# A change to a kernel

A Trainium2 kernel in raw Bass. Each change is traced through the code before it is run; then its result is given, and at the end why.

## The inputs

From the reference program:

~~~python
D_MODEL = 1024
BATCH = 1
SEQ = 512
DEPTH = 2
DEC_BATCH = 8
DEC_SEQ = 8
PAST_LEN = 2048
PAGE_SIZE = 128
N_A = DEPTH // 2
N_B = DEPTH - N_A
MEM_W = D_MODEL // 4
H_MEM = 4
MEM_HD = MEM_W // H_MEM
N_MEM = 256
RET_HD = 128
H_RET = (D_MODEL - MEM_W) // RET_HD
RET_W = H_RET * RET_HD
RET_CHUNK = 128
V_HD = 128
H_MLA = (D_MODEL - MEM_W) // V_HD
MLA_W = H_MLA * V_HD
Q_LORA = 384
KV_LORA = 256
NOPE = 128
ROPE = 64
Q_BLOCK = 128
D_FF = 4 * D_MODEL
ROPE_BASE = 10000.0
EPS = 1e-6
kernel_name = 'yoco_retention_mla_memory_decoder_step'
F32 = jnp.float32
~~~

The reference program's inputs, by name, type and shape:

~~~text
x_prompt: float32 [1, 512, 1024]
x_sample: float32 [8, 8, 1024]
mem_prompt: float32 [1, 256, 1024]
state_ret: float32 [1, 8, 6, 128, 128]
cache_mla: float32 [160, 128, 320]
cache_mem_k: float32 [2, 8, 256, 4, 64]
cache_mem_v: float32 [2, 8, 256, 4, 64]
page_table: int32 [8, 16]
a_norm1: float32 [1, 1024]
a_w_in: float32 [1, 1024, 3328]
a_w_out: float32 [1, 1024, 1024]
b_norm1: float32 [1, 1024]
b_w_in: float32 [1, 1024, 640]
b_q_norm: float32 [1, 384]
b_w_qb: float32 [1, 384, 1152]
b_w_out: float32 [1, 1024, 1024]
kv_norm: float32 [1024]
w_dkv: float32 [1024, 320]
kv_a_norm: float32 [256]
w_uk: float32 [6, 256, 128]
w_uv: float32 [6, 256, 128]
mem_norm: float32 [2, 1024]
w_mem_k: float32 [2, 1024, 256]
w_mem_v: float32 [2, 1024, 256]
mlp_norm: float32 [2, 1024]
w_up: float32 [2, 1024, 4096]
w_down: float32 [2, 4096, 1024]
final_norm: float32 [1024]
~~~

## The kernel

This version passes the check below. Parts that the changes do not touch are left out, as marked.

~~~python
from contextlib import ExitStack
import numpy as np
import concourse.bass as bass
from concourse import mybir
F32 = mybir.dt.float32
F32R = mybir.dt.float32r
I32 = mybir.dt.int32
ALU = mybir.AluOpType
ACT = mybir.ActivationFunctionType
AX = mybir.AxisListType.X
P = 128
D = 1024
KD = D // P
SEQ, NB, TS = 512, 8, 8
NS = NB * TS
ROWS = SEQ + NS
HALF = ROWS // 2
RT = SEQ // P
# ... lines 19 to 21 left out
H_MLA, Q_LORA, KV, NOPE, ROPE = 6, 384, 256, 128, 64
# ... lines 23 to 32 left out
MEM_UNITS = 2 * RT
# ... lines 34 to 39 left out
GROUP = 8
NGROUP = D_FF // (GROUP * P)
NEW = NS
CHUNK = 512
M_Q = 0
M_Z0 = M_Q + 2
M_MEM = M_Z0 + 4
M_Z = M_MEM + 4 * DEPTH - (M_MEM - M_Q)
M_OUT = [0, 0]
M_MLP = [0, 0]
M_OUT[0] = M_Z + 2 + 4 * H_RET
M_MLP[0] = M_OUT[0] + KD
# ... lines 52 to 54 left out
M_OUT[1] = M_QB + H_MLA + H_MLA // 2
M_MLP[1] = M_OUT[1] + KD
# ... lines 57 to 60 left out
LAP = 2 * GROUP
# ... lines 62 to 97 left out
def freed(n):
    return n - plain(max(0, min(n, M_OUT[1]) - M_QB))
X_BANK = [4, 6, 2, 4, 6, 4, 6, 4]
X_AFTER = {3: 0, 4: 1, 5: 3, 6: 4, 7: 5}
def m_z(h, part):
    return M_Z0 + part if h == 0 else M_Z + 2 + 4 * h + part
class Count:
# ... lines 105 to 111 left out
    def value(self):
        return self.n if self.i is None else self.i * self.lap + self.n
def at(pos, i, lap=LAP):
    return pos if i is None else i * lap + pos
def halves(ap):
    return ap.rearrange("p (a b) -> p a b", a=2)
def build(nc, t, o):
    with ExitStack() as ctx:
# ... lines 120 to 154 left out
        xsrow = take("xsrow", [NS, D])
        memrow = take("memrow", [P, 2, D])
# ... lines 157 to 190 left out
        qr = takeB("qr", [P, H_MLA // 2, ROWS])
# ... lines 192 to 244 left out
        ps = ctx.enter_context(nc.psum_tensor("ps", [P, 8, 512], F32))
# ... lines 246 to 248 left out
        mem_in, gain_in = sem("mem_in"), sem("gain_in")
        x_in = [sem(f"x_in{r}") for r in range(RT + 1)]
# ... lines 251 to 255 left out
        res_act = sem("res_act")
        memT_ready, memT_taken = sem("memT_ready"), sem("memT_taken")
        diag_ready, scale_taken = sem("diag_ready"), sem("scale_taken")
        x_hi, x_lo = sem("x_hi"), sem("x_lo")
# ... lines 260 to 282 left out
        qa_hi, qa_lo, qr_ready = sem("qa_hi"), sem("qa_lo"), sem("qr_ready")
# ... lines 284 to 299 left out
        for n in range(CHUNKS + 2):
            if n < CHUNKS:
                t_order += [("keys", n, u) for u in range(3)]
            if n % 4 == 1 and n < CHUNKS:
                t_order.append(("new", n // 4, 0))
            if n < CHUNKS:
                t_order += [("keys", n, u) for u in (3, 4)]
# ... lines 307 to 312 left out
        def t_done(what):
            kind, n, u = what
            if kind == "keys":
                return (l_keys_dve, n + 1) if u == 3 else (l_keys_act, 4 * n + min(u, 3) + 1)
            return {"new": l_new, "probs": l_probs, "back": l_back}[kind], n + 1
        def pair(b):
            return ps[:, b:b + 2, :].rearrange("p a b -> p (a b)")[:, 0:ROWS]
        def wcols(w, col, k=KD):
            return w[0:k * P, col:col + P].rearrange("(k p) n -> p k n", p=P)
        @block.sync
        def _(sp):
            def load(m, src, i=None, k=KD):
                if m >= NRAW or i is not None:
                    sp.wait_ge(wlo_ready, at(m - NRAW + 1, i))
                sp.dma_start(raw[:, m % NRAW, 0:k, :], src).then_inc(w_loaded[m % NRAW], 16)
# ... lines 328 to 336 stand in the diff
                        load(M_MEM + 4 * layer + 2 * which + j, wcols(w[layer], P * j))
            for h in range(1, H_RET):
                for part in range(4):
                    load(m_z(h, part), wcols(wa, RET_W * part + P * h))
            def out_and_mlp(layer, w_out):
                for j in range(KD):
                    load(M_OUT[layer] + j, wcols(w_out, P * j))
                m0 = M_MLP[layer]
                up, down = t["w_up"][layer], t["w_down"][layer]
                with sp.Fori(0, NGROUP) as i:
                    for j in range(GROUP):
                        load(m0 + j, up[:, bass.ds(i * (GROUP * P) + j * P, P)].rearrange("(k p) n -> p k n", p=P), i)
                    for j in range(KD):
                        load(m0 + GROUP + j, down[bass.ds(i * (GROUP * P), GROUP * P), P * j:P * j + P].rearrange("(k p) n -> p k n", p=P), i)
# ... lines 351 to 354 left out
            sp.wait_ge(wlo_ready, m - NRAW + 1)
            kr_w = t["w_dkv"][:, KV:CKR].rearrange("(k p) n -> p k n", p=P)
            for n in range(2):
                sp.dma_start(raw[:, m % NRAW, :, 64 * n:64 * n + 64], kr_w).then_inc(w_loaded[m % NRAW], 16)
            for j in range(5):
                load(M_BIN + j, wcols(t["b_w_in"][0], P * j))
            sp.wait_ge(acc_ready, M_KV + 3)
            sp.dma_start(table[:, :], t["page_table"].rearrange("(a b) n -> a (b n)", a=1)).then_inc(table_in, 16)
            sp.wait_ge(table_in, 16)
            def load_pages(n):
                for bb in range(2):
                    for g in range(4):
                        e = (2 * (n // 4) + bb) * NPAGES + 4 * (n % 4) + g
                        page = sp.value_load(table[0:1, e:e + 1], min_val=0, max_val=t["cache_mla"].shape[0] - 1)
                        sp.dma_start(pages[SLOT[n]][bb][:, g, :],
# ... lines 370 to 372 left out
            for n, j in enumerate(QB):
# ... lines 374 to 377 left out
                sp.wait_ge(wlo_ready, m - NRAW + 1)
                for a in range(2):
                    c = (NOPE + ROPE) * (2 * (j - H_MLA) + a) + NOPE
                    sp.dma_start(raw[:, m % NRAW, 0:3, 64 * a:64 * a + 64],
                                 wq[:, c:c + 64].rearrange("(k p) n -> p k n", p=P)).then_inc(w_loaded[m % NRAW], 16)
            sp.wait_ge(acc_ready, M_OUT[1])
            sp.wait_ge(wlo_ready, M_OUT[1])
            for n in range(1, CHUNKS):
                before = [x for x in range(n) if SLOT[x] == SLOT[n]]
                if before:
                    sp.wait_ge(l_pv, chunk_step(before[-1]) + 1)
                elif SLOT[n] == 4:
                    sp.wait_ge(out_dma, 16 * (2 * DEPTH + 2))
                    sp.wait_ge(u_sc, MEM_UNITS)
                load_pages(n)
            sp.wait_ge(l_pv, chunk_step(12) + 1)
            out_and_mlp(1, t["b_w_out"][0])
            for n in range(RT + 1):
                sp.wait_ge(y_row_dve, n + 1)
                dst = o["y_p"][0, P * n:P * n + P, :] if n < RT else o["y_s"].rearrange("b t d -> (b t) d")
                sp.dma_start(dst[:, 0:512], yrow[n][0:P if n < RT else NS, 0:512]).then_inc(y_out, 16)
            sp.wait_ge(y_out, 16 * (RT + 1))
            sp.wait_ge(y_out_act, 16 * (RT + 1))
# ... lines 401 to 406 left out
        def k_tiles(m):
            return 3 if M_QB <= m < M_OUT[1] else KD
        @block.gpsimd
        def _(pool):
# ... lines 411 to 413 left out
            pool.wait_ge(x_in[RT], 16)
            for dst, name in ((ropeC, "c_ropeC"), (ropeS, "c_ropeS")):
                pool.dma_start(dst[:, :], t[name]).then_inc(consts_in, 16)
            def sample_memory(layer):
                m = mem[layer]
                def keys(b):
                    if b >= 4:
                        pool.wait_ge(ms_tr, NB * layer + b - 3)
                    pool.dma_start(m["kc"][:, b % 4], t["cache_mem_k"][layer, b].rearrange("(r p) h d -> p r (h d)", p=P)).then_inc(ms_kc[b % 4], 16)
# ... lines 423 to 426 left out
                for b in range(4):
                    keys(b)
                for b in range(4):
                    values(b)
                for b in range(4, NB):
                    keys(b)
# ... lines 433 to 473 left out
        def _(pe):
            mm = pe.matmul
            def dense(m, hi, lo, n=HALF, i=None, ready=None, k=None, part=None, half=None, final=None):
                k = k or k_tiles(m)
                part = part or range(k)
                final = k - 1 if final is None else final
                if 0 in part and half != 1:
                    pe.wait_ge(wlo_ready, at(m + 1, i))
                    n_qb = m - 2 - M_QB
                    if i is None and 0 <= n_qb < len(QB) and QB[n_qb] < H_MLA:
                        pe.wait_ge(q_free, plain(n_qb + 1))
                    elif m >= 2 or i is not None:
                        pe.wait_ge(acc_free, at(freed(m - 1), i))
                s = m % NSPLIT
                cols = ((0, 0),) if n != HALF else ((0, 0), (1, HALF)) if half is None else ((half, HALF * half),)
                for kk in part:
                    if ready is not None:
# ... lines 491 to 496 left out
                    last.then_inc(left_ready if half == 0 else acc_ready, 1)
            def tiles(a):
                return lambda kk, col, n: a[:, kk, col:col + n]
            def stats(squares):
                pe.wait_ge(sq_used, squares)
                for c in range(2):
                    last = mm(ps[:, 4 + c, 0:HALF], ones[:, :], ss[:, HALF * c:HALF * c + HALF], start=True, stop=True)
                last.then_inc(ss_ps, 1)
            def warm(turns, bank):
                for _ in range(turns):
                    pe.transpose(ps[:, bank, 0:P], ident[:, :], ident[:, :])
            def x_turn(kk):
# ... lines 509 to 514 stand in the diff
                    if r < RT:
                        last = pe.transpose(ps[:, b, P * r:P * r + P], xrow[:, r, P * kk:P * kk + P], ident[:, :])
                    else:
                        last = pe.transpose(ps[:, b + 1, 0:NS], xsrow[:, P * kk:P * kk + P], ident[0:NS, 0:NS])
                last.then_inc(xT_ready, 1)
# ... lines 520 to 530 stand in the diff
            def memory_turn(n):
                if n == 0:
                    pe.wait_ge(mem_in, 16 * 2)
                    pe.wait_ge(x_lo, KD)
                elif n == 2:
                    pe.wait_ge(scale_taken, 1)
                for kk in range(2):
                    for r in range(2):
                        last = pe.transpose(ps[:, 4 + n, 256 * kk + P * r:256 * kk + P * r + P],
                                            memrow[:, r, P * (2 * n + kk):P * (2 * n + kk) + P], ident[:, :])
                last.then_inc(memT_ready, 1)
            def memory_scales():
                pe.wait_ge(diag_ready, 2)
# ... lines 544 to 683 left out
            def z_tile(h, part, middle=None, u=None):
                for ks in (range(KD // 2), range(KD // 2, KD // 2 + 1), range(KD // 2 + 1, KD)):
                    dense(m_z(h, part), tiles(xh), tiles(xl), part=ks)
                    if middle and 0 in ks:
                        middle(h - 1)
                    if u is not None and KD // 2 in ks:
                        unit_half_a(u)
            def row_scales_between(h):
                row_scales()
            def scales_between(h):
                memory_scales()
            def keys_between(first):
                def middle(h):
                    sample_keys(0, first)
# ... lines 698 to 704 stand in the diff
            x_turn(3)
            query_step(0, 0)
            x_turn(4)
            query_step(0, 1)
            query_step(0, 2)
            query_step(1, 0)
            query_step(1, 1)
            x_turn(5)
            query_step(0, 3)
            query_step(1, 2)
            x_turn(6)
            query_step(1, 3)
# ... lines 717 to 759 left out
            for h in range(1, H_RET):
                for part in range(4):
                    u = unit_of(h, part)
                    def middle(h):
# ... lines 764 to 766 left out
                        if u is not None:
# ... lines 768 to 770 left out
                        if u is not None and part == 0:
# ... lines 772 to 774 left out
                    if u is not None and part % 2:
                        unit_values_a(u)
            def out_part(j, *part):
                dense(M_OUT[0] + j, tiles(mh), tiles(ml), part=part, final=H_RET - 1)
            last = H_RET - 1
            pe.wait_ge(me_lo, MEM_UNITS)
            warm(14, 7)
# ... lines 782 to 792 left out
            warm(24, 7)
            ret_back(last)
            warm(16, 7)
# ... lines 796 to 798 left out
            def out_and_mlp(layer):
                if layer == 1:
                    pe.wait_ge(uv_lo, 1)
                    for j in range(2):
                        dense(M_OUT[1] + j, tiles(mh), tiles(ml), half=1)
                for j in range(2, KD):
                    dense(M_OUT[layer] + j, tiles(mh), tiles(ml))
                x0 = (8, 24)[layer]
                m0, h0 = M_MLP[layer], GROUP * NGROUP * layer
                def group(g):
                    base = LAP * g
                    for j in range(GROUP):
                        if j == 0 and g == 0:
                            dense(m0, tiles(xh), tiles(xl), ready=(x_lo, lambda kk: x0 + kk + 1), part=range(KD - 2))
                            stats((8, 29)[layer])
                            dense(m0, tiles(xh), tiles(xl), ready=(x_lo, lambda kk: x0 + kk + 1), part=range(KD - 2, KD))
                        else:
                            dense(m0 + base + j, tiles(xh), tiles(xl))
                    for j in range(KD - 1):
                        dense(m0 + base + GROUP + j, tiles(mh), tiles(ml),
                              ready=(h_lo, lambda kk: h0 + GROUP * g + kk + 1) if j == 0 else None)
                    for half in range(2):
                        dense(m0 + base + LAP - 1, tiles(mh), tiles(ml), half=half)
# ... lines 822 to 838 left out
            def qb_tile(n):
                if n < M_OUT[1] - M_QB:
                    dense(M_QB + n, tiles(xh), tiles(xl), ready=(qa_lo, lambda kk: kk + 1) if n == 0 else None)
            sample_keys(1, 0)
            sample_keys(1, 1)
            qb_tile(0)
            sample_keys(1, 2)
            sample_keys(1, 3)
            qb_tile(1)
            qb_tile(2)
            sample_scores(1, 0)
            qb_tile(3)
            sample_keys(1, 4)
            sample_keys(1, 5)
            qb_tile(4)
# ... lines 854 to 856 left out
            qb_tile(5)
            sample_values(1, 0)
            sample_scores(1, 1)
            qb_tile(6)
            sample_back(1, 0)
            qb_tile(7)
            sample_turn(1, 1)
            qb_tile(8)
# ... lines 865 to 883 left out
            pe.wait_ge(acc_free, freed(M_OUT[1]))
            pe.wait_ge(q_free, H_MLA)
            pe.wait_ge(qr_ready, H_MLA // 2)
# ... lines 887 to 899 left out
            def turned(kind, n, u=0):
# ... lines 901 to 906 left out
                if kind == "keys":
# ... lines 908 to 926 left out
            for k in range(ITEMS):
# ... lines 928 to 930 left out
                if k >= TURNS:
                    if k == TURNS:
                        pe.wait_ge(uk_T, H_MLA)
                    turned("keys", 0, k - TURNS)
# ... lines 935 to 942 left out
            turned("keys", 0, 3)
# ... lines 944 to 952 left out
            def unit_scores(q):
# ... lines 954 to 961 left out
                else:
                    i, h = (q - MEM_UNITS) // H_MLA, (q - MEM_UNITS) % H_MLA
                    keys = P * (i + 1)
                    mm(ps[:, q % 2, 0:keys], qn[:, h, P * i:P * i + P], kn[:, h, 0:keys], start=True, stop=False)
                    last = mm(ps[:, q % 2, 0:keys], qr[:, h // 2, P * i:P * i + P], krz[:, h % 2, 0:keys], start=False, stop=True)
# ... lines 967 to 1049 left out
            def next_keys(n, u):
                if n > 0:
                    turned("keys", n, u)
            for n in range(-1, CHUNKS + 2):
# ... lines 1054 to 1068 left out
                turned("keys", n, 4)
# ... lines 1070 to 1077 left out
            dense(M_OUT[1], tiles(mh), tiles(ml), half=0)
            turned("back", PAIRS - 1)
            dense(M_OUT[1] + 1, tiles(mh), tiles(ml), half=0)
# ... lines 1081 to 1107 left out
        def _(act):
# ... lines 1109 to 1113 left out
            C = {s: Count(s) for s in (whi_ready, q_free, x_hi, sq_ready, h_hi, std_ready, mem_hi, kv_rows, gate_tanh, me_exp, me_pt,
                                       me_hi, ms_kT, ms_exp, ms_pt, ms_hi, r_act, r_std, r_hi, qa_hi, res_act, memT_taken, acc_free,
                                       kv_act, u_exp, u_pt, u_hi, l_keys_act, l_new, l_exp, l_alpha, uv_hi, y_ready, y_rms, y_row_act, y_sq)}
            f = act.activation
            def w_head(m, i=None):
                act.wait_ge(w_loaded[m % NRAW], at(loaded_value[m], i, 16 * LAP // NRAW))
                if m >= 2 or i is not None:
                    act.wait_ge(acc_ready, at(m - 1, i))
                k = k_tiles(m)
                do(f(wh[:, m % 2, 0:k, :], raw[:, m % NRAW, 0:k, :], ACT.Copy), C[whi_ready])
            def squares(src, n=ROWS):
                if C[sq_ready].n:
                    act.wait_ge(sq_used, C[sq_ready].n)
                do(f(sq[:, 0:n], src, ACT.Square), C[sq_ready])
            def root_table():
                do(f(vec[:, 60:61], vec[:, 60:61], ACT.Sqrt))
            def root(nth, width, out, n=HALF):
                root_table()
                act.wait_ge(ss_ps, nth)
                if n == HALF:
                    do(f(halves(out), ps[:, 4:6, 0:HALF], ACT.Sqrt, bias=EPS, scale=1.0 / width), C[std_ready])
                else:
# ... lines 1136 to 1148 stand in the diff
                do(f(scratch[0:rows, :], src, ACT.Square, accum_out=vec[0:rows, 48 + r:49 + r]))
            def x_head(kk):
                act.wait_ge(xT_ready, kk + 1)
                head(xh[:, kk, :], pair(X_BANK[kk]), G_A1 + kk, C[x_hi])
            def x_keep(kk):
                do(f(res[:, kk, :], pair(X_BANK[kk]), ACT.Copy), C[res_act])
            def row_roots():
                do(f(vec[0:NS, 48 + RT:49 + RT], vec[0:NS, 48 + RT:49 + RT], ACT.Sqrt, bias=EPS, scale=1.0 / D))
                do(f(vec[:, 48:48 + RT], vec[:, 48:48 + RT], ACT.Sqrt, bias=EPS, scale=1.0 / D), C[std_ready])
            def memory_squares(r):
                act.wait_ge(mem_in, 16 * 2)
                do(f(scratch[:, :], memrow[:, r, :], ACT.Square, accum_out=vec[:, 54 + r:55 + r]))
# ... lines 1161 to 1165 left out
            def query_tile(j):
                act.wait_ge(acc_ready, M_Q + j + 1)
                do(f(halves(qm[:, j, :]), acc(M_Q + j), ACT.Copy), C[acc_free])
# ... lines 1169 to 1200 left out
            def sample_heads(layer, g):
                act.wait_ge(ms_otr, 2 * layer + g + 1)
                for a in range(2):
                    for j in range(2):
                        src = ps[64 * a:64 * a + 64, 7, P * j:P * j + P].rearrange("p (b h t) -> p b h t", b=4, h=H_MEM)[:, :, 2 * j + a, :]
                        dst = mh[64 * a:64 * a + 64, 6 + j, SEQ + 32 * g:SEQ + 32 * g + 32].rearrange("p (b t) -> p b t", b=4)
                        do(f(dst, src, ACT.Copy), C[ms_hi])
# ... lines 1208 to 1214 left out
            def ret_back(h):
                act.wait_ge(r_mix, h + 1)
                do(f(mh[:, h, :], onorm[:, :, :].rearrange("p n e -> p (n e)")[:, 0:ROWS], ACT.Copy), C[r_hi])
            def gate(h):
                act.wait_ge(acc_free, freed(m_z(h, 3) + 1))
                do(f(t2[:, :], t1[:, :], ACT.Tanh, scale=0.5), C[gate_tanh])
            def z_tile(h, part, middle=None):
                w_head(m_z(h, part) + 1)
                if middle:
                    middle(h - 1)
                if part == 3:
                    gate(h)
# ... lines 1227 to 1235 stand in the diff
            x_head(3)
            x_head(4)
            x_keep(4)
            x_squares(0)
            x_head(5)
            x_squares(1)
            x_head(6)
            x_keep(6)
            x_head(7)
            x_squares(2)
            x_squares(3)
            x_squares(RT)
            row_roots()
            w_head(M_Z0)
# ... lines 1250 to 1254 left out
            w_head(M_Z0 + 1)
# ... lines 1256 to 1263 left out
            w_head(M_Z0 + 2)
# ... lines 1265 to 1267 left out
            w_head(M_Z0 + 3)
# ... lines 1269 to 1274 left out
            w_head(M_MEM)
# ... lines 1276 to 1285 left out
            w_head(M_MEM + 1)
# ... lines 1287 to 1290 left out
            w_head(M_MEM + 2)
            w_head(M_MEM + 3)
            sample_heads(0, 0)
            sample_exp(0, 1)
            w_head(M_MEM + 4)
            sample_turn(0, 1)
            w_head(M_MEM + 5)
            w_head(M_MEM + 6)
            w_head(M_MEM + 7)
            sample_heads(0, 1)
            kv_to_rows(0)
            kv_to_rows(1)
            w_head(m_z(1, 0))
            kv_to_rows(2)
            kv_to_rows(3)
            for h in range(1, H_RET):
                for part in range(4):
                    u = unit_of(h, part)
                    def middle(h):
# ... lines 1310 to 1313 left out
                        if u is not None:
# ... lines 1315 to 1320 left out
                    if u is not None and part % 2:
                        unit_values_a(u)
            last = H_RET - 1
            w_head(M_OUT[0] + 1)
            ret_rows(last)
            root_table()
            ret_out(last)
            ret_back(last)
            def out_and_mlp(layer, g_next):
                for j in range(KD):
                    w_head(M_OUT[layer] + j + 2)
                    act.wait_ge(acc_free, freed(M_OUT[layer] + j + 1))
                    squares(res[:, j, :])
                    head(xh[:, j, :], res[:, j, :], G_MLP + 8 * layer + j, C[x_hi])
                m0 = M_MLP[layer]
                root((3, 7)[layer], D, rstd[:, :])
# ... lines 1337 to 1346 stand in the diff
                            for c in range(2):
                                part = slice(HALF * c, HALF * c + HALF)
                                act.wait_ge(y_res, c + 1)
                                if c == 0:
                                    act.wait_ge(sq_used, C[sq_ready].n)
                                do(f(sq[:, part], res[:, j, part], ACT.Square), C[y_sq])
                                do(f(ytmp[:, j, part], res[:, j, part], ACT.Copy, scale=gain[:, G_FIN + j:G_FIN + j + 1]), C[y_ready])
                        elif last:
                            act.wait_ge(acc_free, freed(m + 1))
                            squares(res[:, j, :])
                            if g_next is not None:
                                head(xh[:, j, :], res[:, j, :], g_next + j, C[x_hi])
                            else:
                                do(f(ytmp[:, j, :], res[:, j, :], ACT.Copy, scale=gain[:, G_FIN + j:G_FIN + j + 1]), C[y_ready])
                        if m + 2 < M_END:
                            w_head(m + 2, i)
# ... lines 1363 to 1371 left out
            for m in range(M_KV, M_QB):
                for kk in range(3 * (m - M_KV), min(3 * (m - M_KV) + 3, KD)):
                    head(mh[:, kk, :], res[:, kk, :], G_B1 + kk, C[mem_hi])
                w_head(m + 2)
# ... lines 1376 to 1388 left out
            def qb_tile(n):
                m, j = M_QB + n, QB[n]
                if n == 0:
                    for c in range(2):
                        act.dma_start(uk[:, c, :, :], t["w_uk"][:, P * c:P * c + P, :].rearrange("h p n -> p h n")).then_inc(uk_in, 16)
                    act.wait_ge(qa_lo, 3)
                    for c in range(2):
                        act.dma_start(uv[:, c, :, :], t["w_uv"][:, P * c:P * c + P, :].rearrange("h p n -> p h n")).then_inc(uv_in, 16)
                if m + 2 < M_OUT[1]:
                    w_head(m + 2)
                if j < H_MLA:
                    act.wait_ge(acc_ready, m + 1)
                    do(f(halves(qn[:, j, :]), acc(m), ACT.Copy), C[q_free])
            sample_keys(1, 0)
            sample_keys(1, 1)
            qb_tile(0)
            sample_keys(1, 2)
            sample_keys(1, 3)
            qb_tile(1)
            qb_tile(2)
            qb_tile(3)
            sample_exp(1, 0)
            sample_keys(1, 4)
            sample_keys(1, 5)
            qb_tile(4)
            sample_turn(1, 0)
            sample_keys(1, 6)
            sample_keys(1, 7)
# ... lines 1417 to 1424 stand in the diff
                if not 0 <= n < CHUNKS:
                    return
                x = t_at["keys", n, u]
                act.wait_ge(l_tr, x + 1)
                if n >= 2:
                    act.wait_ge(l_sc, chunk_step(n - 2) + 1)
                do(f(cTs[n % 2][:, 4 * u:4 * u + 4, :], ps[:, 4 + x % 2, :].rearrange("p (g k) -> p g k", g=4), ACT.Copy), C[l_keys_act])
            for e in range(0, ITEMS, 2):
                if e == 2:
                    sample_heads(1, 1)
                if e == 12:
                    keys(0, 0)
# ... lines 1437 to 1442 left out
            def unit_exp(q):
# ... lines 1444 to 1454 left out
                else:
                    i = (q - MEM_UNITS) // H_MLA
                    keys = P * (i + 1)
                    do(f(mE[:, q % 2, 0:keys], ps[:, q % 2, 0:keys], ACT.Exp, bias=vec[:, v + 4:v + 5], scale=vec[:, 48 + i:49 + i],
                         accum_out=vec[:, v + 8:v + 9]), C[u_exp])
            def unit_turn(q):
# ... lines 1461 to 1465 left out
                keys = CHUNK if q < MEM_UNITS else P * ((q - MEM_UNITS) // H_MLA + 1)
                do(f(mPT[:, q % 2, 0:keys], ps[:, 2, 0:keys], ACT.Copy), C[u_pt])
# ... lines 1468 to 1493 left out
            def next_keys(n, u):
                if n > 0:
                    keys(n, u)
            keys(0, 1)
            keys(0, 2)
            act.wait_ge(out_dma, 16 * 2 * DEPTH)
            for n in range(-1, CHUNKS + 1):
# ... lines 1501 to 1510 left out
                keys(n, 4)
# ... lines 1512 to 1517 left out
            w_head(M_OUT[1])
            w_head(M_OUT[1] + 1)
# ... lines 1520 to 1538 left out
        def _(dve):
# ... lines 1540 to 1544 left out
            C = {s: Count(s) for s in (wlo_ready, acc_free, diag_ready, scale_taken, sq_used, mem_lo, x_lo, h_lo,
                                       me_max, me_norm, me_lo, ms_q, ms_max, ms_o, ms_lo, r_dve, r_masked, r_st, r_state, r_var, r_norm, r_mix, r_lo,
                                       c_done, c_row, qa_lo, qr_ready, uk_T, kv_dve, l_q, u_max, u_norm, u_lo,
                                       l_keys_dve, l_probs, l_back, l_max, l_o, l_fin, uv_lo, y_inv, y_row_dve, y_res, y_ss)}
            tt, stt, ts, copy = dve.tensor_tensor, dve.scalar_tensor_tensor, dve.tensor_scalar, dve.tensor_copy
            def w_tail(m, i=None):
                dve.wait_ge(whi_ready, at(m + 1, i))
                k = k_tiles(m)
                do(tt(wl[:, m % 2, 0:k, :], raw[:, m % NRAW, 0:k, :], wh[:, m % 2, 0:k, :].bitcast(F32), ALU.subtract), C[wlo_ready])
            def tail(dst, src, g, hi, count):
                do(stt(dst, src, gain[:, g:g + 1], hi.bitcast(F32), ALU.mult, ALU.subtract), count)
            def add_squares(first, n=ROWS):
                dve.wait_ge(sq_ready, C[sq_used].n + 1)
                if first is None:
                    do(tt(ss[:, 0:n], ss[:, 0:n], sq[:, 0:n], ALU.add), C[sq_used])
                else:
                    if first:
                        dve.wait_ge(ss_ps, first)
                    do(copy(ss[:, 0:n], sq[:, 0:n]), C[sq_used])
            def invert(nth, out):
                dve.wait_ge(std_ready, nth)
                do(dve.reciprocal(out, out))
            def scaled(m, out, r):
                dve.wait_ge(acc_ready, m + 1)
                do(tt(halves(out), acc(m), halves(r), ALU.mult), C[acc_free])
            def x_keep(kk):
# ... lines 1571 to 1578 stand in the diff
                dve.wait_ge(std_ready, 1)
                dve.wait_ge(gain_in, 16 * 3)
                do(dve.reciprocal(vec[:, 48:48 + RT], vec[:, 48:48 + RT]))
                do(dve.reciprocal(vec[0:NS, 48 + RT:49 + RT], vec[0:NS, 48 + RT:49 + RT]))
                do(ts(t1[0:NS, SEQ:ROWS], ident[0:NS, 0:NS], vec[0:NS, 48 + RT:49 + RT], None, ALU.mult))
                for r in range(RT):
                    do(ts(t1[:, P * r:P * r + P], ident[:, :], vec[:, 48 + r:49 + r], None, ALU.mult), C[diag_ready] if r == RT - 1 else own)
            def row_scales():
                dve.wait_ge(ss_ps, 1)
                do(copy(rstd[:, :], pair(6)), C[scale_taken])
            def memory_diagonals():
                dve.wait_ge(std_ready, 2)
                do(dve.reciprocal(vec[:, 54:56], vec[:, 54:56]))
# ... lines 1592 to 1640 left out
            def sample_sum(layer, g):
                dve.wait_ge(ms_exp, 2 * layer + g + 1)
                do(dve.reciprocal(vec[:, 35:36], vec[:, 34:35]))
# ... lines 1644 to 1646 left out
            def sample_low(layer, g):
                dve.wait_ge(ms_hi, 4 * (2 * layer + g + 1))
                for a in range(2):
                    for j in range(2):
                        src = ps[64 * a:64 * a + 64, 7, P * j:P * j + P].rearrange("p (b h t) -> p b h t", b=4, h=H_MEM)[:, :, 2 * j + a, :]
                        sl = (slice(64 * a, 64 * a + 64), 6 + j, slice(SEQ + 32 * g, SEQ + 32 * g + 32))
                        do(tt(ml[sl].rearrange("p (b t) -> p b t", b=4), src,
                              mh[sl].bitcast(F32).rearrange("p (b t) -> p b t", b=4), ALU.subtract),
                           C[ms_lo] if a and j else own)
# ... lines 1656 to 1723 left out
                do(stt(z[:, h % 2, 3, :], t2[:, :], 1.0, t1[:, :], ALU.add, ALU.mult))
            def z_tile(h, part, middle=None, end=None):
                w_tail(m_z(h, part) + 1)
                if middle:
                    middle(h - 1)
                z_take(h, part)
                if end:
                    end(h - 1)
                if part == 3:
                    gate(h)
            do(dve.memset(gn[:, :], 1.0))
            do(dve.memset(mem[0]["qblk"][:, :, :, :], 0.0))
# ... lines 1736 to 1743 stand in the diff
            x_keep(3)
            x_tail(3)
            x_tail(4)
            x_keep(5)
            x_tail(5)
            x_tail(6)
            x_keep(7)
            x_tail(7)
            w_tail(M_Z0)
            row_diagonals()
            w_tail(M_Z0 + 1)
            row_scales()
# ... lines 1756 to 1762 left out
            w_tail(M_Z0 + 2)
# ... lines 1764 to 1767 left out
            w_tail(M_Z0 + 3)
# ... lines 1769 to 1773 left out
            w_tail(M_MEM)
# ... lines 1775 to 1782 left out
            w_tail(M_MEM + 1)
            memory_tail(1, 6)
            memory_tail(1, 7)
            sample_sum(0, 0)
            memory_tile(0)
            sample_norm(0, 0)
            w_tail(M_MEM + 2)
# ... lines 1790 to 1792 left out
            w_tail(M_MEM + 3)
            sample_low(0, 0)
            memory_tile(2)
            w_tail(M_MEM + 4)
            sample_sum(0, 1)
            memory_tile(3)
            sample_norm(0, 1)
            w_tail(M_MEM + 5)
            memory_tile(4)
            w_tail(M_MEM + 6)
            w_tail(M_MEM + 7)
            memory_tile(5)
            sample_low(0, 1)
            memory_tile(6)
            w_tail(m_z(1, 0))
            memory_tile(7)
            dve.wait_ge(consts_in, 16 * 8)
            for h in range(1, H_RET):
                for part in range(4):
                    u = unit_of(h, part)
                    def middle(h):
                        if u is not None and part % 2 == 0:
# ... lines 1815 to 1817 left out
                        if u is not None and part % 2 == 0:
                            unit_norm_a(u)
                    def end(h):
                        (ret_scores, ret_update, ret_out, ret_back)[part](h)
                        if u is not None and part % 2:
# ... lines 1823 to 1825 left out
            w_tail(M_OUT[0] + 1)
# ... lines 1827 to 1831 left out
            def out_and_mlp(layer, g_next):
                for j in range(KD):
                    add_residual(M_OUT[layer] + j, j)
                    w_tail(M_OUT[layer] + j + 2)
                    add_squares((2, 6)[layer] if j == 0 else None)
                    dve.wait_ge(x_hi, C[x_lo].n + 1)
                    tail(xl[:, j, :], res[:, j, :], G_MLP + 8 * layer + j, xh[:, j, :], C[x_lo])
                m0, h0 = M_MLP[layer], GROUP * NGROUP * layer
                invert((3, 7)[layer], rstd[:, :])
                def group(base, i=None):
                    last = i is None
                    for j in range(GROUP):
# ... lines 1844 to 1852 stand in the diff
                            for c in range(2):
                                dve.wait_ge(*((acc_ready, M_END) if c else (left_ready, 2 * NGROUP + 2)))
                                part = slice(HALF * c, HALF * c + HALF)
                                do(tt(res[:, j, part], res[:, j, part], ps[:, 2 * (m % 2) + c, 0:HALF], ALU.add), C[y_res])
                                dve.wait_ge(y_sq, c + 1)
                                do(tt(ss[:, part], ss[:, part], sq[:, part], ALU.add), C[y_ss])
                            continue
                        add_residual(m, j, i)
                        if last:
                            add_squares((3, 7)[layer] if j == 0 else None)
                            if g_next is not None:
                                dve.wait_ge(x_hi, C[x_lo].n + 1)
                                tail(xl[:, j, :], res[:, j, :], g_next + j, xh[:, j, :], C[x_lo])
                        if m + 2 < M_END:
                            w_tail(m + 2, i)
                with dve.Fori(0, NGROUP - 1) as i:
                    for c, lap in ((C[wlo_ready], LAP), (C[acc_free], LAP), (C[h_lo], GROUP)):
                        c.enter(i, lap)
                    group(0, i)
                for c in (C[wlo_ready], C[acc_free], C[h_lo]):
                    c.leave(NGROUP - 1)
# ... lines 1874 to 1887 stand in the diff
                do(tt(t1[:, :], t1[:, :], t2[:, :], ALU.add))
                for nth, (out, a, b) in enumerate(outs):
                    do(tt(out, t1[a:b, :], r[a:b, :], ALU.mult), signal if nth == len(outs) - 1 else own)
            dve.wait_ge(b_in, 16 * 4)
            def input_tails(first, stop):
                for kk in range(first, stop):
                    dve.wait_ge(mem_hi, 16 + kk + 1)
                    tail(ml[:, kk, :], res[:, kk, :], G_B1 + kk, mh[:, kk, :], C[mem_lo])
            for m in range(M_KV, M_QB):
                if m < M_KV + 2:
                    if m > M_KV:
                        input_tails(3, 6)
                    scaled(m, cT[:, m - M_KV, :], rstd[:, :])
                    w_tail(m + 2)
# ... lines 1902 to 1904 left out
                elif m == M_KV + 2:
                    do(dve.memset(krz[:, :, :], 0.0))
                    input_tails(6, KD)
                    rotary(m, ((krz[0:64, 0, :], 0, 64), (krz[64:P, 1, :], 64, P)), rstd[:, :], own, m + 2)
                elif m < M_BIN + 3:
                    j = m - M_BIN
                    scaled(m, qa[:, j, :], rstd[:, :])
                    w_tail(m + 2)
                    add_squares(5 if j == 0 else None)
                    dve.wait_ge(qa_hi, j + 1)
                    tail(xl[:, j, :], qa[:, j, :], G_BQ + j, xh[:, j, :], C[qa_lo])
                else:
                    scaled(m, qm[:, m - M_BIN - 3, :], rstd[:, :])
                    w_tail(m + 2)
                    if m == M_BIN + 3:
                        do(dve.memset(mem[1]["qblk"][:, :, :, :], 0.0))
                        invert(5, rcn[:, :])
                    else:
                        for c in range(2):
# ... lines 1924 to 1930 stand in the diff
                    rows = vec[:, 42:42 + RT]
                    do(dve.reciprocal(rows, rows))
# ... lines 1933 to 1939 stand in the diff
            qb_tile(1)
            qb_tile(2)
            sample_max(1, 0)
            qb_tile(3)
            sample_sum(1, 0)
            qb_tile(4)
# ... lines 1946 to 1954 stand in the diff
            def norms(rows, heads):
                size = rows.stop - rows.start
                return rqs[rows, :].rearrange("p (b t) -> p b t", t=TS).unsqueeze(1).to_broadcast([size, heads, NB, TS])
            def rope_queries(half, which):
                for a in range(2):
                    do(tt(qs[64 * half:64 * half + 64, which, :, :].rearrange("p b (j a t) -> p a j b t", a=2, t=TS)[:, a],
                          qr[64 * a:64 * a + 64, :, SEQ:ROWS].rearrange("p j (b t) -> p j b t", t=TS),
                          norms(slice(64 * a, 64 * a + 64), H_MLA // 2), ALU.mult))
            for k in range(ITEMS):
                if k == 3:
                    sample_low(1, 1)
                if k == 6:
# ... lines 1967 to 1986 left out
            def latent_queries(half, which, c, count=own):
                rows, src = (slice(0, P), slice(0, P)) if half is None else (slice(64 * half[0], 64 * half[0] + 64), slice(64 * half[1], 64 * half[1] + 64))
                do(tt(qs[rows, which, :, :].rearrange("p b (h t) -> p h b t", t=TS),
                      ps[src, 6 + c, 0:H_MLA * NS].rearrange("p (h b t) -> p h b t", h=H_MLA, t=TS), norms(src, H_MLA), ALU.mult), count)
            def unit_max(q):
                if not 0 <= q < UNITS:
                    return
                v = 16 * (q % 2)
                dve.wait_ge(u_sc, q + 1)
                if q < MEM_UNITS:
                    do(dve.reduce_max(vec[:, v:v + 2], ps[:, q % 2, :].rearrange("p (b m) -> p b m", b=2), AX))
                    do(ts(vec[:, v + 4:v + 6], vec[:, v:v + 2], -MEM_SCALE, None, ALU.mult), C[u_max])
                else:
                    i = (q - MEM_UNITS) // H_MLA
                    last = ps[:, q % 2, P * i:P * i + P]
                    do(tt(last, last, diag[:, :], ALU.add))
                    do(dve.reduce_max(vec[:, v:v + 1], ps[:, q % 2, 0:P * (i + 1)], AX))
                    do(ts(vec[:, v + 4:v + 5], vec[:, v:v + 1], vec[:, 52 + i:53 + i], None, ALU.mult), C[u_max])
# ... lines 2005 to 2023 left out
            def keys(n, u):
                if not 0 <= n < CHUNKS:
                    return
                x = t_at["keys", n, u]
                dve.wait_ge(l_tr, x + 1)
                if n >= 2:
                    dve.wait_ge(l_sc, chunk_step(n - 2) + 1)
                do(copy(cTs[n % 2][:, 4 * u:4 * u + 4, :], ps[:, 4 + x % 2, :].rearrange("p (g k) -> p g k", g=4)), C[l_keys_dve])
# ... lines 2032 to 2061 left out
                if s % 5 == 0:
                    do(copy(vec[:, 40:41], total))
                    do(copy(sA[:, :], ps[:, 7, 0:KV]), C[l_o])
                else:
                    dve.wait_ge(l_alpha, s - s // 5)
                    alpha = vec[:, 38 + s % 2:39 + s % 2]
                    do(stt(vec[:, 40:41], vec[:, 40:41], alpha, total, ALU.mult, ALU.add))
                    do(stt(sA[:, :], sA[:, :], alpha, ps[:, 7, 0:KV], ALU.mult, ALU.add), C[l_o])
                if s % 5 == 4:
                    do(dve.reciprocal(vec[:, 41:42], vec[:, 40:41]))
                    if s >= 5:
                        dve.wait_ge(l_tr, t_at["back", s // 5 - 1, 0] + 1)
                    do(ts(sO[:, :], sA[:, :], vec[:, 41:42], None, ALU.mult), C[l_fin])
# ... lines 2075 to 2086 stand in the diff
                if 0 <= n - 2 < CHUNKS and (n - 2) % 4 == 0:
                    sample_update(5 * ((n - 2) // 4))
                unit_norm(2 * (n - 1) + 1)
                unit_norm(2 * n)
                unit_values(2 * (n - 2) + 1)
                if 0 <= n - 1 < CHUNKS:
                    sample_max(chunk_step(n - 1))
                if 0 <= n - 2 < CHUNKS:
                    sample_update(chunk_step(n - 2))
                if n > 0:
                    keys(n, 3)
                unit_values(2 * (n - 1))
                if 0 <= n < CHUNKS and n % 4 == 0:
                    sample_max(5 * (n // 4))
                unit_max(2 * n + 1)
                if n % 4 == 2 and n > 2:
                    back(n // 4 - 1)
                if n >= 0:
                    unit_max(2 * (n + 1))
            probs(CHUNKS - 1)
            unit_values(UNITS - 1)
            w_tail(M_OUT[1])
            sample_update(chunk_step(CHUNKS - 1))
            w_tail(M_OUT[1] + 1)
# ... lines 2111 to 2160 left out
_INS = ["x_prompt", "x_sample", "mem_prompt", "state_ret", "cache_mla", "cache_mem_k", "cache_mem_v", "page_table",
# ... lines 2162 to 2179 left out
~~~

## The check

Each version is built for the chip and then run in the instruction-level simulator with its race detector on. The run must end, and the outputs must be finite and agree with the reference within bounds. A version can fail by a data race, a semaphore race, a deadlock, NaN or inf, wrong values, a read of memory that it has not written, or a refusal by the build. The simulator fills memory that was never written with NaN and refuses most reads of bytes that still belong to an earlier tile.

## Change 1, to the kernel above

~~~diff
--- before.py
+++ after.py
@@ -328,9 +328,12 @@
             for dst, name in ((ident, "c_ident"), (gain, "gains"), (ones, "c_ones")):
                 sp.dma_start(dst[:, :], t[name]).then_inc(gain_in, 16)
             wa = t["a_w_in"][0]
-            sp.wait_ge(x_in[RT], 16)
+            sp.wait_ge(x_in[RT - 1], 16)
             for part in range(4):
                 load(m_z(0, part), wcols(wa, RET_W * part))
+                if part == 0:
+                    for n in range(2):
+                        sp.dma_start(memrow[:, n, :], t["mem_prompt"][0, P * n:P * n + P, :]).then_inc(mem_in, 16)
             for layer in range(DEPTH):
                 for which, w in enumerate((t["w_mem_k"], t["w_mem_v"])):
                     for j in range(2):
@@ -509,6 +512,8 @@
                 b = X_BANK[kk]
                 if kk in X_AFTER:
                     pe.wait_ge(x_lo, X_AFTER[kk] + 1)
+                    if X_AFTER[kk] % 2 == 0:
+                        pe.wait_ge(res_act, X_AFTER[kk] // 2 + 1)
                 for r in range(RT + 1):
                     if kk == 0:
                         pe.wait_ge(x_in[r], 16)
@@ -520,11 +525,13 @@
             def query_step(j, kk):
                 if j and kk == 0:
                     pe.wait_ge(x_lo, 3)
+                    pe.wait_ge(res_act, 2)
                 dense(M_Q + j, tiles(xh), tiles(xl), ready=(x_lo, lambda kk: kk + 1), part=range(kk, kk + 1))
             def row_scales():
                 pe.wait_ge(diag_ready, 1)
                 pe.wait_ge(gain_in, 16 * 3)
                 pe.wait_ge(x_lo, 7)
+                pe.wait_ge(res_act, 4)
                 for r in range(RT):
                     mm(ps[:, 6, P * r:P * r + P], ones[:, :], t1[:, P * r:P * r + P], start=True, stop=True)
                 mm(ps[:, 7, 0:NS], ones[0:NS, :], t1[0:NS, SEQ:ROWS], start=True, stop=True).then_inc(ss_ps, 1)
@@ -698,7 +705,7 @@
                     sample_keys(0, first + 1)
                 return middle
             pe.wait_ge(gain_in, 16 * 3)
-            warm(20, 0)
+            warm(8, 0)
             x_turn(0)
             x_turn(1)
             x_turn(2)
@@ -1136,13 +1143,11 @@
                     do(f(out, ps[:, 4, 0:n], ACT.Sqrt, bias=EPS, scale=1.0 / width), C[std_ready])
             def head(dst, src, g, count):
                 do(f(dst, src, ACT.Copy, scale=gain[:, g:g + 1]), count)
+            act.dma_start(xsrow[:, :], t["x_sample"].rearrange("b t d -> (b t) d")).then_inc(x_in[RT], 16)
             for n in range(RT):
                 act.dma_start(xrow[:, n, :], t["x_prompt"][0, P * n:P * n + P, :]).then_inc(x_in[n], 16)
-            act.dma_start(xsrow[:, :], t["x_sample"].rearrange("b t d -> (b t) d")).then_inc(x_in[RT], 16)
             for j in range(2):
                 act.dma_start(raw[:, M_Q + j, :, :], wcols(t["a_w_in"][0], 4 * RET_W + P * j)).then_inc(w_loaded[M_Q + j], 16)
-            for n in range(2):
-                act.dma_start(memrow[:, n, :], t["mem_prompt"][0, P * n:P * n + P, :]).then_inc(mem_in, 16)
             def x_squares(r):
                 act.wait_ge(x_in[r], 16)
                 rows, src = (P, xrow[:, r, :]) if r < RT else (NS, xsrow[:, :])
@@ -1227,9 +1232,9 @@
             act.wait_ge(gain_in, 16 * 3)
             do(f(vec[:, 60:61], ones[:, 0:1], ACT.Sqrt))
             x_head(0)
+            w_head(M_Q)
             x_head(1)
             x_keep(0)
-            w_head(M_Q)
             x_head(2)
             x_keep(2)
             w_head(M_Q + 1)
@@ -1337,10 +1342,10 @@
                 def group(base, i=None):
                     last = i is None
                     for j in range(GROUP):
+                        w_head(m0 + base + j + 2, i)
                         act.wait_ge(acc_free, at(freed(m0 + base + j + 1), i))
                         do(f(t2[:, :], t1[:, :], ACT.Square))
                         do(f(mh[:, j, :], t2[:, :], ACT.Copy), C[h_hi])
-                        w_head(m0 + base + j + 2, i)
                     for j in range(KD):
                         m = m0 + base + GROUP + j
                         if last and m == M_END - 1:
@@ -1417,8 +1422,8 @@
             qb_tile(5)
             qb_tile(6)
             sample_exp(1, 1)
+            sample_heads(1, 0)
             qb_tile(7)
-            sample_heads(1, 0)
             sample_turn(1, 1)
             qb_tile(8)
             def keys(n, u):
@@ -1571,8 +1576,6 @@
                 dve.wait_ge(x_hi, kk + 1)
                 do(copy(res[:, kk, :], pair(X_BANK[kk])))
             def x_tail(kk):
-                if kk % 2 == 0:
-                    dve.wait_ge(res_act, kk // 2 + 1)
                 dve.wait_ge(x_hi, kk + 1)
                 tail(xl[:, kk, :], pair(X_BANK[kk]), G_A1 + kk, xh[:, kk, :], C[x_lo])
             def row_diagonals():
@@ -1736,8 +1739,8 @@
             dve.wait_ge(gain_in, 16 * 3)
             C[acc_free].n = 2
             x_tail(0)
+            w_tail(M_Q)
             x_keep(1)
-            w_tail(M_Q)
             x_tail(1)
             x_tail(2)
             w_tail(M_Q + 1)
@@ -1844,9 +1847,9 @@
                         m = m0 + base + j
                         dve.wait_ge(acc_ready, at(m + 1, i))
                         do(stt(halves(t1[:, :]), acc(m), 0.0, halves(rstd[:, :]), ALU.max, ALU.mult), C[acc_free])
+                        w_tail(m + 2, i)
                         dve.wait_ge(h_hi, at(h0 + base // 2 + j + 1, i, GROUP))
                         do(tt(ml[:, j, :], t2[:, :], mh[:, j, :].bitcast(F32), ALU.subtract), C[h_lo])
-                        w_tail(m + 2, i)
                     for j in range(KD):
                         m = m0 + base + GROUP + j
                         if last and m == M_END - 1:
@@ -1874,14 +1877,16 @@
                 group(LAP * (NGROUP - 1))
             out_and_mlp(0, G_KVN)
             invert(4, rstd[:, :])
-            def rotary(m, outs, r, signal, between=None):
+            def rotary(m, outs, r, signal, between=None, inside=None):
                 dve.wait_ge(acc_ready, m + 1)
                 do(tt(halves(t1[:, :]), acc(m), halves(ropeCb[:, :]), ALU.mult))
-                if between is not None and between < M_OUT[1]:
-                    w_tail(between)
                 for a in range(4):
                     b = 32 * (a ^ 1)
                     do(tt(halves(t2[32 * a:32 * a + 32, :]), acc(m)[b:b + 32], halves(ropeSb[b:b + 32, :]), ALU.mult), C[acc_free] if a == 3 else own)
+                if inside is not None:
+                    inside()
+                if between is not None and between < M_OUT[1]:
+                    w_tail(between)
                 if r is None:
                     do(tt(outs, t1[:, :], t2[:, :], ALU.add), signal)
                     return
@@ -1924,7 +1929,7 @@
                             do(stt(cT[:, c, :], cT[:, c, :], gain[:, G_KVA + c:G_KVA + c + 1], rcn[:, :], ALU.mult, ALU.mult),
                                C[c_done] if c else own)
             mem_queries(1)
-            def qb_tile(n):
+            def qb_tile(n, inside=None):
                 m, j = M_QB + n, QB[n]
                 if n == 0:
                     invert(6, rqs[:, :])
@@ -1933,7 +1938,7 @@
                     do(ts(vec[:, 48:48 + RT], rows, MLA_SCALE, None, ALU.mult))
                     do(ts(vec[:, 52:52 + RT], rows, -MLA_SCALE, None, ALU.mult))
                 if j >= H_MLA:
-                    rotary(m, qr[:, j - H_MLA, :], None, C[qr_ready], m + 2)
+                    rotary(m, qr[:, j - H_MLA, :], None, C[qr_ready], m + 2, inside)
                 elif m + 2 < M_OUT[1]:
                     w_tail(m + 2)
             qb_tile(0)
@@ -1946,9 +1951,10 @@
             qb_tile(5)
             sample_norm(1, 0)
             sample_max(1, 1)
-            qb_tile(6)
-            sample_sum(1, 1)
-            sample_low(1, 0)
+            def first_samples():
+                sample_sum(1, 1)
+                sample_low(1, 0)
+            qb_tile(6, first_samples)
             qb_tile(7)
             qb_tile(8)
             sample_norm(1, 1)
@@ -2075,12 +2081,12 @@
             dve.wait_ge(ab_ps, 1)
             latent_queries(None, 0, 0)
             latent_queries(None, 1, 1, C[l_q])
-            unit_max(0)
-            keys(0, 3)
             latent_queries((1, 0), 3, 0)
             latent_queries((0, 1), 4, 0)
             latent_queries((1, 0), 4, 1)
             latent_queries((0, 1), 5, 1, C[l_q])
+            unit_max(0)
+            keys(0, 3)
             dve.wait_ge(out_dma, 16 * 2 * DEPTH)
             for n in range(-1, CHUNKS + 1):
                 probs(n - 2)
~~~

### Trace

1. Hunks in order.
 - SP start: waits `x_in[RT - 1]`; the `memrow` loads (`mem_in`) move to SP after `part == 0`.
 - `x_turn`, `query_step`, `row_scales` gain `res_act` waits (banks 2 to 7).
 - `warm(20, 0)` becomes `warm(8, 0)`.
 - ACT DMAs: `xsrow` first, `memrow` gone.
 - ACT and DVE prologue: `w_head(M_Q)` and `w_tail(M_Q)` move earlier.
 - `group` on ACT and DVE: the weight split goes ahead of the `t2`/`mh`/`ml` work.
 - ACT `sample_heads(1, 0)` moves before `qb_tile(7)`.
 - DVE `x_tail` loses its `res_act` wait.
 - `rotary` places `w_tail` later and takes `inside`; `qb_tile(6, first_samples)` uses it.
 - `unit_max(0)` and `keys(0, 3)` move after four `latent_queries`.

2. SP and the first DMAs. `x_in[3]` receives 16 from ACT's last `xrow` DMA, so the new wait is met. `load(m_z(0, 0))` has m = 2. It can wait only if m >= NRAW, and NRAW is not printed. ACT loads slots 0 and 1 unconditionally. Could `mem_in` mix sources? Both increments still sum to 32 and both readers wait `16 * 2`, the full total, so partial completions do not matter. `x_in[RT]` still has one DMA, and PE, Pool and ACT wait 16 on it. With RT = 4 it is a separate semaphore. If m = 2 carries no wait, the memory loads cannot depend on their consumers.

3. Bank reuse after `x_tail` loses its wait. Does any PE write overtake ACT's `x_keep`? ACT keeps kk = 0, 2, 4, 6, giving `res_act` 1, 2, 3, 4.
 - kk = 3 rewrites banks 4,5 after tile 0: `x_lo >= 1`, `res_act >= 1`.
 - kk = 4 rewrites 6,7 after tile 1: `x_lo >= 2`; DVE's `x_keep(1)` precedes `x_tail(1)`.
 - kk = 5 follows tile 3: `x_lo >= 4`, again a DVE keep.
 - kk = 6 follows tile 4: `x_lo >= 5`, `res_act >= 3`.
 - kk = 7 follows tile 5: `x_lo >= 6`.
 - `query_step(1, 0)` writes banks 2,3 after tile 2: `x_lo >= 3`, `res_act >= 2`.
 - `row_scales` writes 6,7 after tile 6: `x_lo >= 7`, `res_act >= 4`.
 - `memory_turn(0)` follows tile 7: `x_lo >= 8`, a DVE keep.
Every write over a kept bank is ordered.

4. Deadlock from those waits? ACT runs x_head(0), w_head(M_Q), x_head(1), x_keep(0). PE issues turns 0, 1 and 2 before turn 3 waits for `res_act` 1, so `xT_ready` 2 is available. `x_keep(2)` follows x_head(2), which needs turn 2 only. `x_keep(4)` needs turn 4, issued before turn 6. `x_keep(6)` needs turn 6, and `row_scales` comes after. DVE's `w_tail(M_Q)` needs `whi_ready` 1, produced before x_head(1). Its `x_keep(1)` then meets x_hi 2. No cycle.

5. Does a reader of `res` lose its order after ACT's copies? DVE's `row_scales` waits `ss_ps` 1, raised by a PE instruction behind `res_act >= 4`. `row_diagonals` also waits `std_ready` 1, which ACT raises after all four keeps. The later `add_residual` use lies behind both.

6. Two readers of one bank. After x_head(4), ACT issues `x_keep(4)` reading banks 6,7, while DVE's `x_tail(4)` waits only x_hi 5 and reads the same pair. Tiles 2 and 6 match; tile 0 has w_head between. The Trainium skill (PSUM page) says ACT and DVE reads of the same bank and quadrant at once raise PSUM_COLLISION on silicon, reads against reads included, and can return wrong data. The old `res_act` wait excluded this. Is it a fault under the stated check? As a memory race there is no write: the destinations are `res` and `xl`, which are distinct, and step 3 orders the next PE write. Whether the simulator reports a read against a read as a bank conflict is not shown. This stays an open risk, real on a chip.

7. The MLP group. For up tile m, `w_head(m + 2)` waits `acc_ready` m+1, so PE has finished with `wh[m % 2]`. PE's own `wlo_ready` m+1 wait means DVE's split of m has read it. Taking j = 0: ACT splits m+2, then waits acc_free for m and squares `t1`. DVE frees m, then `w_tail(m + 2)` waits `whi_ready` m+3, which ACT raises before the square. DVE then waits `h_hi`. No cycle; before, both ran in the opposite order. Is `t1` overwritten early? The next stt is still behind the `h_hi` wait. Is `t2` overwritten early? ACT's next Square waits the next `acc_free`, which DVE issues after its subtraction. At j = 7, m+2 is the second down tile, with the same indices as before. In the loop each counter still advances once per tile, so lap values hold.

8. `rotary`. `w_tail(between)` with m+2 comes after the `acc_ready` m+1 wait and writes `wl[m % 2]`, free by then. It reads `raw` and `wh` and touches neither `t1` nor `t2`. `acc_free` now comes earlier, but only after the last of five PSUM reads. At M_KV+2 the ACT split of m+2 is waiting on `w_loaded` and `acc_ready`, so it closes.

9. `qb_tile(6, first_samples)`. `inside` runs only if `QB[6] >= H_MLA`; `QB` is not printed, so this cannot be confirmed. Given a rotary tile, DVE waits `ms_exp` 4 from ACT's `sample_exp(1, 1)`, then `ms_hi` 12 from `sample_heads(1, 0)`. ACT reaches that after w_head(M_QB+8), needing `acc_ready` M_QB+7, that is tile 6 itself. `sample_heads` waits `ms_otr` 3, from PE's `sample_back(1, 0)` right after tile 6. DVE did `sample_norm(1, 0)` and `sample_max(1, 1)` before tile 6. PE tile 7 needs `wlo_ready` M_QB+8, raised in DVE's qb_tile(5). So no engine waits on DVE's postponed w_tail(M_QB+8) before it can release DVE. `sample_low` writes `ml` and reads bank 7 and `mh`; `sample_sum` uses `vec`.

10. ACT's earlier `sample_heads(1, 0)` puts the qb_tile(7) copy later. PE tile 7 is already issued after sample_back, and any `q_free` count it needs comes from ACT's tile 5 or before. Tile 8 can wait on tile 6, also earlier. No cycle.

11. Latent queries. All four moved calls read banks 6,7 behind `ab_ps` 1 and have no wait of their own. They write `qs`, unlike `unit_max(0)` (`vec`, bank 0) and `keys(0, 3)` (`cTs`). `l_q` reaches its two values in order. DVE still serves both delayed calls before waiting `out_dma`. PE cannot need them for `ab_ps`, which already passed. The shorter warm only writes fewer unused transposes to bank 0.

12. Weighing. The write-after-read cases and all waits close. The riskiest new access is PE's `x_turn(6)` over banks 6,7, closed by `pe.wait_ge(res_act, X_AFTER[kk] // 2 + 1)`. Two residual risks remain: the ACT/DVE shared reads of step 6, possible only if the check counts reads, and the unseen `QB[6]`. The printed dependencies favour a pass, with a bank conflict the likeliest alternative.

Verdict before the run: it passes the check (chance of passing: 66 in 100).

### Result

The version failed with a data race.

~~~text
PsumBankConflict: PSUM bank conflict (core 0): Activation READ(ps) and the earlier DVE READ(ps) both use PSUM bank 4, partitions 0-31, and nothing orders them: the earlier instruction is DVE instruction #3 and engine Activation is only synchronized with DVE instructions through #0.
Prior Instruction I-16851 : DVE TensorScalarPtr wait:S[x_hi]>=1 out=[dt.float32r@xl_51_set:[[4608, 128], [1, 576]]] in=[dt.float32@ps_set+2048:[[4096, 128], [1, 576]], dt.float32@gain_61_set:[[69, 128], [1, 1]], dt.float32@xh_50_set:[[4608, 128], [1, 576]]] op0=AluOpType.mult reverse0=False op1=AluOpType.subtract reverse1=False apply_transpose=False is_tensor_scalar_addr=False is_scalar_tensor_tensor=True is_tensor_tensor_scan=False negate_second_output=False  update:S[x_lo]++1
Current Instruction I-14453 : ACT Activation wait:S[x_hi]>=2 out=[dt.float32@res_49_set:[[4608, 128], [1, 576]]] in=[dt.float32@ps_set+2048:[[4096, 128], [1, 576]], 0, 1, 0] func=ActivationFunctionType.Copy  update:S[res_act]++1
~~~

## Trying a fix

Step 6 found it. The message shows tile 0, bank 4: ACT's `x_keep(0)`, waiting `x_hi` 2, against DVE's earlier `x_tail(0)`, waiting `x_hi` 1. The intervening `w_head` orders nothing. Restoring `x_tail`'s `res_act` wait cures tiles 0, 2, 4 and 6 together.

~~~diff
--- before.py
+++ after.py
@@ -1577,4 +1577,6 @@
                 do(copy(res[:, kk, :], pair(X_BANK[kk])))
             def x_tail(kk):
+                if kk % 2 == 0:
+                    dve.wait_ge(res_act, kk // 2 + 1)
                 dve.wait_ge(x_hi, kk + 1)
                 tail(xl[:, kk, :], pair(X_BANK[kk]), G_A1 + kk, xh[:, kk, :], C[x_lo])
~~~

Each even `x_tail` again reads its banks after ACT's keep; the odd keeps and tails are both on DVE. The added PE waits become redundant but harmless. `x_keep(0)` needs only turns 0 and 1, both before turn 3's wait, so the prologue should not deadlock. The remaining risk is a hidden second fault around `first_samples`, where `QB[6]` and parts of the sample helpers are left out. Chance of passing: 84 in 100.

The patched version passed the check.

The run confirms the restored wait; the patched version was not run on a chip. It cures the fault: each even tail again follows ACT's keep. It gives up their overlap and takes back one deletion, leaving the rest of the change in place. The added PE `res_act` waits are now implied by `x_lo` and could go. The feared second fault around `first_samples` did not appear.

## Why change 1 failed

The deciding rule comes from the message and from the Trainium skill's PSUM page: ScalarE and VectorE accesses to one bank and quadrant must be ordered, reads against reads included.

Before the change, `dve.wait_ge(res_act, kk // 2 + 1)` made each even tail follow ACT's keep. The `res_act` waits put on PE order its later writes, not the two readers.

A chip would be harmed when the reads overlap: the same page measures that pairing as raising `PSUM_COLLISION`, with mostly wrong data returned.

The trace in hindsight. Step 6 found the fault and then let it go. It cited the collision rule, noted that "The old `res_act` wait excluded this", and then argued "As a memory race there is no write", although the cited rule includes reads against reads.

It also led with `x_keep(4)` and set tile 0 aside with "tile 0 has w_head between". That is no protection: `w_head(M_Q)` sits on ACT and makes ACT wait for no DVE instruction. Tiles 2, 4 and 6 have the same unordered pair, likely caught next (not run); the restored wait covers them as well.

Step 3 checked only PE writes against earlier reads. Comparing `x_tail`'s only remaining semaphore wait, `x_hi`, with `x_keep`, which follows that increment, would have shown two unordered readers. Step 12 then named `x_turn(6)` as the riskiest access and kept the real one only as a residual risk, "possible only if the check counts reads".

To carry over. When a wait moves from one PSUM reader to the engine that later writes the bank, check that the two readers on different engines are still ordered with each other, because ScalarE and VectorE reads of one bank and quadrant conflict without any write.
